# A change to a kernel

A Trainium2 kernel in Tile. Each change is traced through the code before it is run; then its result is given, and at the end why.

## The inputs

From the reference program:

~~~python
D_MODEL = 1024
BATCH = 1
SEQ = 256
DEPTH = 2
GRID_W = 64
CTX_LEN = 256
HEAD_DIM = 64
ROPE_BASE = 10000.0
Q_BLOCK = 128
NORM_EPS = 1e-6
LN_EPS = 1e-5
CONV_CH = D_MODEL // 2
CONV_WIDTH = 31
GQA_HEADS = (D_MODEL // 2) // HEAD_DIM
GQA_KV_HEADS = GQA_HEADS // 4
GQA_GROUP = GQA_HEADS // GQA_KV_HEADS
GQA_Q_W = GQA_HEADS * HEAD_DIM
GQA_KV_W = GQA_KV_HEADS * HEAD_DIM
EVEN_IN = 2 * CONV_CH + GQA_Q_W + 2 * GQA_KV_W
EVEN_MIX = CONV_CH + GQA_Q_W
DIFF_HEADS = D_MODEL // (2 * HEAD_DIM)
DIFF_V_DIM = 2 * HEAD_DIM
DIFF_QK_W = DIFF_HEADS * 2 * HEAD_DIM
ODD_IN = 3 * DIFF_QK_W
FFN_DIM = (7 * D_MODEL) // 2
N_EXPERTS = 8
TOP_K = 2
N_EVEN = (DEPTH + 1) // 2
N_ODD = DEPTH // 2
kernel_name = 'hybrid_conv_gqa_diffattn_moe_dit'
_drawn_inputs = setup_inputs
def setup_inputs(seed: int = 0) -> dict:
    key = jax.random.key(seed)
    ks = iter(jax.random.split(key, 32))
    f32 = jnp.float32
    D, F = D_MODEL, FFN_DIM
    def nrm(shape, scale):
        return jax.random.normal(next(ks), shape, f32) * scale
    def gain(shape):
        return 1.0 + nrm(shape, 0.02)
    return {
        'x': nrm((BATCH, SEQ, D), 1.0),
        'c': nrm((BATCH, D), 1.0),
        'ctx': nrm((BATCH, CTX_LEN, D), 1.0),
        'c_ctx': nrm((D,), 1.0),
        'ada_w': nrm((DEPTH, D, 6 * D), 0.5 * D ** -0.5),
        'ada_b': nrm((DEPTH, 6 * D), 0.02),
        'norm1_g': gain((DEPTH, D)),
        'norm2_g': gain((DEPTH, D)),
        'ev_w_in': nrm((N_EVEN, D, EVEN_IN), D ** -0.5),
        'ev_conv_w': nrm((N_EVEN, CONV_WIDTH, CONV_CH), CONV_WIDTH ** -0.5),
        'ev_ln_g': gain((N_EVEN, CONV_CH)),
        'ev_ln_b': nrm((N_EVEN, CONV_CH), 0.02),
        'ev_q_norm_g': gain((N_EVEN, HEAD_DIM)),
        'ev_k_norm_g': gain((N_EVEN, HEAD_DIM)),
        'ev_w_out': nrm((N_EVEN, EVEN_MIX, D), EVEN_MIX ** -0.5),
        'ev_ffn_wg': nrm((N_EVEN, D, F), D ** -0.5),
        'ev_ffn_wu': nrm((N_EVEN, D, F), D ** -0.5),
        'ev_ffn_wd': nrm((N_EVEN, F, D), F ** -0.5),
        'od_w_in': nrm((N_ODD, D, ODD_IN), D ** -0.5),
        'od_lam': nrm((N_ODD, 4, HEAD_DIM), 0.1),
        'od_subln_g': gain((N_ODD, DIFF_V_DIM)),
        'od_w_out': nrm((N_ODD, DIFF_HEADS * DIFF_V_DIM, D), (DIFF_HEADS * DIFF_V_DIM) ** -0.5),
        'od_router_w': nrm((N_ODD, D, N_EXPERTS), D ** -0.5),
        'od_moe_wg': nrm((N_ODD, N_EXPERTS, D, F), D ** -0.5),
        'od_moe_wu': nrm((N_ODD, N_EXPERTS, D, F), D ** -0.5),
        'od_moe_wd': nrm((N_ODD, N_EXPERTS, F, D), F ** -0.5),
        'final_norm_g': gain((D,)),
    }
def setup_inputs(seed=0):
    import zlib
    import numpy as np
    out = dict(_drawn_inputs(seed))
    spreads = {}
    factors = {'norm1_g': 5.401,
     'norm2_g': 3.923,
     'ev_ln_g': 8.0,
     'ev_ln_b': 8.0,
     'ev_q_norm_g': 8.0,
     'ev_k_norm_g': 8.0,
     'od_lam': 3.533,
     'od_subln_g': 8.0,
     'final_norm_g': 2.783}
    for name, (base, spread) in spreads.items():
        noise = np.random.default_rng([zlib.crc32(name.encode()), seed]).standard_normal(out[name].shape)
        drawn = base * np.exp(spread * noise) if base else spread * noise
        out[name] = __import__('jax').numpy.asarray(drawn.astype(out[name].dtype))
    for name, factor in factors.items():
        out[name] = (out[name] * factor).astype(out[name].dtype)
    return out
~~~

## The kernel

This version passes the check below. Parts that the changes do not touch are left out, as marked.

~~~python
import math
from contextlib import ExitStack
import numpy as np
import concourse.bass as bass
import concourse.tile as tile
from concourse import mybir
from concourse.masks import make_identity
F32 = mybir.dt.float32
F32R = mybir.dt.float32r
I32 = mybir.dt.int32
AF = mybir.ActivationFunctionType
OP = mybir.AluOpType
# ... lines 13 to 17 left out
class Stream:
    def __init__(self, nc, pool, source, order, raw):
# ... lines 20 to 23 left out
        self.tiles, self.left, self.parts = {}, {}, {}
        self.free = [(f"whi{i}", f"wlo{i}") for i in range(4)]
        self.home = set(self.free)
        self.slot = {}
# ... lines 28 to 30 left out
        if order is not None:
# ... lines 32 to 34 left out
    def start(self):
        if self.order is not None:
            self.pump()
    def more(self, tags):
        self.free += tags
        self.home |= set(tags)
    def fewer(self, tags):
        self.home -= set(tags)
        self.free = [t for t in self.free if t in self.home]
# ... lines 44 to 46 left out
    def once(self, pair):
        if self.order is not None:
            self.rawfree.append(tuple(pair))
            self.start()
    def load(self, key):
        whole = [t for t in self.rawfree if not isinstance(t, tuple) or key[0] != "ada"]
# ... lines 53 to 55 left out
        self.rawfree = [x for x in self.rawfree if x is not t]
# ... lines 57 to 68 left out
        self.tiles[key] = t
# ... lines 70 to 72 left out
    def pump(self):
        while self.next_dma < len(self.dmas):
# ... lines 75 to 77 left out
    def used(self, key, n=1):
# ... lines 79 to 81 left out
        if self.order is not None:
            self.pump()
    def raw(self, key):
        self.log.append(("n", key))
        if self.order is None and key not in self.tiles:
            self.load(key)
        assert key in self.tiles, key
        return self.tiles[key]
    def split(self, key, half):
        assert key in self.tiles, key
# ... lines 92 to 102 left out
        for i, x in enumerate(src):
            self.nc.scalar.copy(hi[:, i * n:(i + 1) * n], x)
        self.parts[key, half] = (hi, lo)
        self.slot[key, half] = tags
        self.pending.append((key, src, hi, lo))
    def low(self):
        while self.pending:
            key, src, hi, lo = self.pending.pop(0)
            n = 1024 // len(src)
            for i, x in enumerate(src):
# ... lines 113 to 115 left out
    def step(self, n=1):
        if self.order is None:
            return
        self.low()
        self.ticks += 1
        while n > 0 and self.free and self.next_split < len(self.splits):
            key, half = self.splits[self.next_split]
            if key not in self.tiles or self.ticks - self.born[key] < self.lag:
                return
            self.split(key, half)
            self.next_split += 1
            n -= 1
    def get(self, key, half):
        self.log.append(("s", key, half))
        if self.order is None:
            if key not in self.tiles:
                self.load(key)
            self.split(key, half)
            self.low()
        else:
            while (key, half) not in self.parts:
                k = self.splits[self.next_split]
                if k[0] not in self.tiles:
                    self.low()
                self.split(*k)
                self.next_split += 1
        if any(r[2] is self.parts[key, half][0] for r in self.pending):
            self.low()
        return self.parts[key, half]
    def done(self, key, *halves):
        for h in halves:
            self.parts.pop((key, h))
            tags = self.slot.pop((key, h))
            if tags in self.home:
                self.free.append(tags)
def build(nc, tc, a, out, order, dbg=None, stop=None):
    ctx = ExitStack()
    pool = ctx.enter_context(tc.tile_pool(name="sb", bufs=1))
    psum = ctx.enter_context(tc.tile_pool(name="ps", bufs=1, space=bass.MemoryType.PSUM))
    ctx.enter_context(tc.manual_schedule())
    def T(shape, name, dt=F32, tag=None, bufs=1):
        return pool.tile(shape, dt, name=name, tag=tag or name, bufs=bufs)
    PB = {"mm": 4, "tr": 2, "av": 1, "ad": 1}
    def PS(tag, shape=None):
        t = psum.tile([128, 512], F32, name=tag, tag=tag, bufs=PB[tag])
        return t
# ... lines 162 to 164 left out
    def SM(n, name="sm", dt=F32):
        return pool.tile([128, n], dt, name=name, tag=f"sm{n}_{dt}", bufs=12)
    dump = (lambda n, t: dbg(n, t)) if dbg else (lambda n, t: None)
    mm = nc.tensor.matmul
    def mm3(o, L, R, first, last):
        mm(o, L[0], R[0], start=first, stop=False)
        mm(o, L[0], R[1], start=False, stop=False)
        mm(o, L[1], R[0], start=False, stop=last)
    def parts(hi, lo, src):
        nc.scalar.copy(hi, src)
        nc.vector.tensor_tensor(lo, src, hi.bitcast(F32), op=OP.subtract)
    kview = lambda ap, n: ap.rearrange("(k p) n -> p k n", p=128)
    def source(key):
        kind = key[0]
        if kind == "ada":
            w, c, kk, width = a["ada_w"][key[1]], key[2], 8, 256
# ... lines 181 to 188 stand in the diff
            w = a["ev_w_out"][0] if key[1] == 0 else a["od_w_out"][0]
            return w[key[3] * 512:(key[3] + 1) * 512, key[2] * 512:(key[2] + 1) * 512].rearrange(
                "(k p) n -> p k n", p=128)
        if kind in ("fg", "fu"):
            w = a["ev_ffn_wg" if kind == "fg" else "ev_ffn_wu"][0]
            return w[:, key[1] * 256:(key[1] + 1) * 256].rearrange("(k p) n -> p k n", p=128)
        if kind == "fd":
            return a["ev_ffn_wd"][0][key[1] * 256:(key[1] + 1) * 256, :].rearrange("(k p) n -> p k n", p=128)
        if kind == "odin":
            c0 = key[1] * 1024 + key[2] * 256
            return a["od_w_in"][0][:, c0:c0 + 256].rearrange("(k p) n -> p k n", p=128)
        e, c, i = key[1:]
        if kind in ("g", "u"):
            w = a["od_moe_wg" if kind == "g" else "od_moe_wu"][0][e]
# ... lines 203 to 206 left out
    ws = Stream(nc, pool, source, order, raws)
# ... lines 208 to 267 left out
    def ada_half(l, m, half, native, tag="ad", evac="ad", ahead=True):
# ... lines 269 to 271 left out
        ps = PS(tag)
        for cb in range(2):
            key = ("ada", l, m * 4 + half * 2 + cb)
            o = ps[:, cb * 256:cb * 256 + 256]
            if native:
                r = ws.raw(key).rearrange("p (k n) -> p k n", k=8)
                for k in range(8):
                    mm(o[0:2], s32[:, k, :], r[:, k, :], start=k == 0, stop=k == 7)
                    if k == 3:
                        yield
                ws.used(key, 2)
                yield
            else:
                for h in range(2):
                    un = [x.rearrange("p (k n) -> p k n", k=4) for x in ws.get(key, h)]
                    for k in range(4):
                        for q in range(2):
                            mm(o, s4[:, h * 4 + k, :], un[q][:, k, :], start=h == 0 and k == 0 and q == 0,
                               stop=h == 1 and k == 3 and q == 1)
                    ws.done(key, h)
                    if ahead:
                        ws.step()
                    yield
        nr = 2 if native else 4
        row = W("row")
        nc.scalar.copy(row[0:nr], ps[0:nr])
        yield
        ps = PS(evac)
        for j in range(4):
            tr(ps[:, j * nr:(j + 1) * nr], row[0:nr, j * 128:(j + 1) * 128])
        yield
        j0 = half * 4
        b0 = l * 48 + m * 8 + j0
        bias = prmT[:, b0:b0 + 4].unsqueeze(2).to_broadcast([128, 4, 2])
        if native:
            nc.vector.tensor_tensor(t[:, j0:j0 + 4], ps[:, 0:8].rearrange("p (j s) -> p j s", j=4), bias, op=OP.add)
        else:
            nc.vector.tensor_reduce(t[:, j0:j0 + 4], ps[:, 0:16].rearrange("p (j h s) -> p j s h", j=4, h=2),
                                    op=OP.add, axis=AX.X)
            nc.vector.tensor_tensor(t[:, j0:j0 + 4], t[:, j0:j0 + 4], bias, op=OP.add)
        yield
    def ada(l, m, native):
        for half in range(2):
            yield from ada_half(l, m, half, native)
    def run(g, n=10 ** 9):
        for _ in range(n):
            try:
                next(g)
            except StopIteration:
                return False
        return True
    def norm_cols(l, which):
        g = prmT[:, 96 + 16 * which + 8 * l:96 + 16 * which + 8 * l + 8].unsqueeze(2).to_broadcast([128, 8, 2])
        A = T([128, 8, 2], f"nA{l}{which}")
        nc.vector.scalar_tensor_tensor(A, mod[l, 1 + 3 * which], 1.0, g, op0=OP.add, op1=OP.mult)
        return A, mod[l, 3 * which]
    def gates(l, m, ns, g):
        for s in range(ns):
            for h in range(2):
                p = PS("tr")
                for j in range(4):
                    c = mod[l, m][:, h * 4 + j, s:s + 1]
                    mm(p[:, j * 128:(j + 1) * 128], c.to_broadcast([128, 128]), ident, start=True, stop=True)
                nc.scalar.copy(g[s][:, h * 512:(h + 1) * 512], p)
                yield
    def powm(src, n, scale, eps):
        v = SM(n, "v")
        nc.vector.tensor_scalar(v, src, scale, eps, op0=OP.mult, op1=OP.add)
# ... lines 340 to 342 left out
    def rms_rows(ts, xn):
        ss, rs = {}, {}
        n = len(ts)
        for i in range(n + 2):
# ... lines 347 to 351 left out
            if i >= 2:
                nc.vector.tensor_scalar(xn[i - 2], X[ts[i - 2]], rs.pop(i - 2), None, op0=OP.mult)
            yield
# ... lines 355 to 357 left out
    def norm_T(xn, AB, hi, lo, dst=None, tags=("mm",)):
# ... lines 359 to 361 left out
        for k in range(8):
# ... lines 363 to 365 left out
            h = W("h", n * 128) if dst is None else dst[:, k]
            nc.scalar.activation(h[:, 0:256], p[:, 0:256], AF.Identity, scale=A[:, k, 0:1], bias=B[:, k, 0:1])
            if n > 2:
                nc.vector.tensor_scalar(h[:, 256:512], p[:, 256:512], A[:, k, 1:2], B[:, k, 1:2], op0=OP.mult,
                                        op1=OP.add)
            if hi is not None:
                if prev is not None:
                    parts(hi[:, k - 1, :], lo[:, k - 1, :], prev)
                prev = h
            yield
        if hi is not None:
            parts(hi[:, 7, :], lo[:, 7, :], prev)
    def norm_into(xn, AB, h, use):
        for k, _ in enumerate(norm_T(xn, AB, *h, tags=("tr", "tr", "av"))):
            ws.step()
# ... lines 381 to 384 left out
    def new_h(name):
        return (T([128, 8, 512], name + "hi", F32R, tag="hThi"), T([128, 8, 512], name + "lo", F32R, tag="hTlo"))
    xn = xn_tiles(4)
    run(rms_rows(range(4), xn))
    hT = new_h("hT")
# ... lines 390 to 392 left out
    def scaled(k):
        p = [PS("mm") for _ in range(2)]
# ... lines 395 to 397 left out
        nc.vector.tensor_scalar(scr[k][:, 256:512], p[1][:, 0:256], A[:, k, 1:2], None, op0=OP.mult)
    last = None
    for i in range(4):
        m, half = 1 - i // 2, i % 2
        cur = ada_half(0, m, half, i == 3, ("ad", "av")[i % 2], "tr", i < 2)
        for j in range(4):
            run(cur, 1)
            if last is not None:
                run(last, 1)
            if i == 2 and j == 3:
                nc.vector.scalar_tensor_tensor(A, mod[0, 1], 1.0, prmT[:, 96:104].unsqueeze(2).to_broadcast([128, 8, 2]),
                                               op0=OP.add, op1=OP.mult)
# ... lines 410 to 414 left out
    run(last)
    ws.step()
    ws.low()
    B = mod[0, 0]
    for k in range(8):
        for s in range(2):
            c = slice(s * 256, s * 256 + 256)
            nc.scalar.activation(hT[0][:, k, c], scr[k][:, c], AF.Identity, bias=B[:, k, s:s + 1])
            nc.vector.scalar_tensor_tensor(hT[1][:, k, c], scr[k][:, c], B[:, k, s:s + 1],
                                           hT[0][:, k, c].bitcast(F32), op0=OP.add, op1=OP.subtract)
        ws.step()
    dump("hT0", hT[0].bitcast(F32))
    if stop == "norm1":
        ctx.close()
        return ws
    ypad = T([128, 4, 2, 286], "ypad", tag="cA")
    for j in range(4):
        nc.gpsimd.memset(ypad[:, j, :, 0:15], 0.0)
        nc.gpsimd.memset(ypad[:, j, :, 271:286], 0.0)
    cw = T([128, 4, 31], "cw")
    p = PS("tr")
# ... lines 436 to 464 stand in the diff
                nc.vector.scalar_tensor_tensor(cacc[:, j], ypad[:, j, :, w:w + 256], cw[:, j, w:w + 1], cacc[:, j],
                                               op0=OP.mult, op1=OP.add)
                yield
            while (j, "done") not in cpool:
                yield
            nc.vector.tensor_tensor(cacc[:, j], cacc[:, j], cpool[j].rearrange("p (s n) -> p s n", s=2), op=OP.add)
            cpool[j, "added"] = True
            yield
    def conv_p():
        todo = [(j, w) for j in range(4) for w in range(31 - NP, 31)]
        prod = {}
        def product(i):
            j, w = todo[i]
            first = w == 31 - NP
            o = pool.tile([128, 512], F32, name="cp", tag="ptlo" if first else "pthi", bufs=2)
            nc.scalar.activation(o.rearrange("p (s n) -> p s n", s=2), ypad[:, j, :, w:w + 256], AF.Copy,
                                 scale=cw[:, j, w:w + 1])
            if first:
                cpool[j] = o
            prod[i] = o
# ... lines 485 to 491 stand in the diff
                nc.gpsimd.tensor_tensor(cpool[j], cpool[j], prod.pop(i), op=OP.add)
            if w == 30:
                cpool[j, "done"] = True
            yield
    convg, convp = conv_v(), conv_p()
    def conv_rest():
        while run(convg, 1):
            run(convp, 2)
# ... lines 500 to 521 stand in the diff
    for i, g in enumerate((gq, gk)):
        for t in range(2):
            nc.gpsimd.tensor_tensor(CG[:, i, t], ropc[:, 0, t], g, op=OP.mult)
            gv = g.rearrange("p (x h i) -> p x h i", x=2, h=2)
            sv = ropc[:, 1, t].rearrange("p (x h i) -> p x h i", x=2, h=2)
            ov = SG[:, i, t].rearrange("p (x h i) -> p x h i", x=2, h=2)
            for h in range(2):
                nc.gpsimd.tensor_tensor(ov[:, :, h, :], sv[:, :, h, :], gv[:, :, 1 - h, :], op=OP.mult)
    def rope(o, x, cos, sin, nh, tmp):
        x3 = x.rearrange("p (h d) -> p h d", d=64)
        o3 = o.rearrange("p (h d) -> p h d", d=64)
        t5 = tmp.rearrange("p (h x f i) -> p h x f i", h=nh, x=2, f=2)
        x5 = x.rearrange("p (h x f i) -> p h x f i", h=nh, x=2, f=2)
        s4_ = sin.rearrange("p (x f i) -> p x f i", x=2, f=2)
        for f in range(2):
            sb = s4_[:, :, f, :].unsqueeze(1).to_broadcast([128, nh, 2, 16])
# ... lines 538 to 544 stand in the diff
    un = [[t.rearrange("p (k n) -> p k n", k=4) for t in ws.get(("win", 3, 0), h)] for h in range(2)]
    def kv_proj(t):
        o = bkv[t // 2][:, (t % 2) * 256:(t % 2) * 256 + 256]
        for k in range(8):
            mm3(o, [x[:, k, t * 128:(t + 1) * 128] for x in hT], [x[:, k % 4, :] for x in un[k // 4]], k == 0, k == 7)
    def heads(ap):
        return ap.rearrange("p (h d) -> p h d", d=64)
    def rope_or_gain(t, i, nh, src, r, dst, xq, tmp):
        nc.vector.tensor_tensor(heads(xq), heads(src), r.unsqueeze(2).to_broadcast([128, nh, 64]), op=OP.mult)
        if t < 2:
            rope(dst, xq, CG[:, i, t], SG[:, i, t], nh, tmp)
        else:
            nc.vector.tensor_tensor(heads(dst), heads(xq), (gq, gk)[i].unsqueeze(1).to_broadcast([128, nh, 64]),
                                    op=OP.mult)
    kst, krs, qst, qrs = {}, {}, {}, {}
    def kv_a(t):
# ... lines 561 to 564 left out
        nc.vector.tensor_reduce(ss, heads(w[:, 0:128]), op=OP.add, axis=AX.X)
# ... lines 566 to 583 left out
    def q_proj(t):
        for k in range(8):
            mm3(bq[t], [x[:, k, t * 128:(t + 1) * 128] for x in hT], [x[:, k % 2, :] for x in un[k // 2]],
                k == 0, k == 7)
    def q_a(t):
        sq = W("sq")
        nc.scalar.activation(sq, bq[t], AF.Square)
        ss = SM(8)
        nc.vector.tensor_reduce(ss, heads(sq), op=OP.add, axis=AX.X)
        qst[t] = powm(ss, 8, 1.0 / 64, 1e-6)
    def q_b(t):
        qr = T([128, 512], "qr", tag=f"x{t}")
        xq, tmp = W("qn"), W("qt")
        rope_or_gain(t, 0, 8, bq[t], qst.pop(t), qr, xq, tmp)
        qrs[t] = qr
    def q_T(t):
# ... lines 600 to 603 left out
        def evac():
            for g in range(2):
                parts(qT[0][g][:, :, t * 128:(t + 1) * 128], qT[1][g][:, :, t * 128:(t + 1) * 128],
                      p[:, g * 256:(g + 1) * 256].rearrange("p (j n) -> p j n", j=2))
        return evac
    kv_proj(0)
    ws.step()
    conv(2, 1)
    kv_proj(1)
    kv_a(0)
    ws.step()
    conv(1, 1)
    kv_proj(2)
    kv_b(0)
    kv_a(1)
    ws.step()
    conv(1, 1)
# ... lines 621 to 630 stand in the diff
    q_proj(0)
    kv_b(3)
    conv(1, 0)
    q_a(0)
    kv_T(0)()
    conv(0, 1)
    q_b(0)
    conv(2, 1)
    q_proj(1)
    q_a(1)
    kv_T(2)()
    conv(0, 1)
    q_b(1)
    conv(2, 1)
    q_proj(2)
    q_a(2)
    q_T(0)()
# ... lines 648 to 658 stand in the diff
        e = q_T(2)
        yield
        e()
        e = q_T(3)
        yield
# ... lines 664 to 672 stand in the diff
                n -= 1
            else:
                fillers.pop(0)
    def row_max(sc):
        mx = SM(1, "mx")
        nc.vector.tensor_reduce(mx, sc, op=OP.max, axis=AX.X)
        nm = SM(1, "nm")
        nc.vector.tensor_scalar(nm, mx, -0.125, None, op0=OP.mult)
        return nm
    def row_exp(sc, nm):
        pt = pool.tile([128, 512], F32, name="p", tag="p", bufs=4)[:, :sc.shape[1]]
        sm = SM(1, "sum")
# ... lines 685 to 687 left out
    def ev_A(i):
# ... lines 689 to 691 left out
        st[i] = sc = PS("mm")[:, :nk]
        q = [qT[q][g][rs, (h // 2) % 2, t * 128:(t + 1) * 128] for q in range(2)]
        k = [kT[q][rs, g, 512 - nk:512] for q in range(2)]
        mm3(sc, q, k, True, True)
# ... lines 696 to 699 left out
    def ev_B(i):
# ... lines 701 to 703 left out
        nc.vector.tensor_scalar(pt, pt, r, None, op0=OP.mult)
    def ev_C(i):
        pt, _ = st[i]
# ... lines 707 to 717 left out
    av = {}
    def ev_D(u):
# ... lines 720 to 723 left out
        if j % 2 == 0:
            av[0] = PS("av")
        o = av[0][:, (j % 2) * 256:(j % 2) * 256 + 256]
        g = j // 2
        for b in range(nb):
            mm3(o, [vv[q][:, 4 - nb + b, g].rearrange("p u d -> p (u d)") for q in range(2)],
                [x[:, b, :] for x in hl], b == 0, b == nb - 1)
    def ev_E(u):
        t, h = units[2 * u]
        g = h // 4
        for s in range(2):
            rs = slice(s * 64, s * 64 + 64)
            src = av[0].rearrange("p (j s n) -> p s j n", j=2, s=2)[rs, s]
            parts(cat[0][rs, 4 + 2 * g:6 + 2 * g, t * 128:(t + 1) * 128],
                  cat[1][rs, 4 + 2 * g:6 + 2 * g, t * 128:(t + 1) * 128], src)
    yn = {}
    def conv_ln():
        yn[0] = T([128, 4, 512], "yn", tag="cA")
        mv = T([128, 4, 2], "mv")
        for t in range(4):
            p = PS("ad")
            for j in range(4):
                tr(p[:, j * 128:(j + 1) * 128], cacc[:, j, t // 2, (t % 2) * 128:(t % 2) * 128 + 128])
            yield
            nc.scalar.copy(yn[0][:, t], p)
            bs = SM(6, "bs")
            nc.vector.bn_stats(bs, p)
            nc.vector.bn_aggr(mv[:, t], bs)
            yield
        r = powm(mv[:, :, 1], 4, 1.0, 1e-5)
        yield
        for t in range(4):
            nc.vector.tensor_scalar(yn[0][:, t], yn[0][:, t], mv[:, t, 0:1], r[:, t:t + 1], op0=OP.subtract,
                                    op1=OP.mult)
    def conv_silu():
        for j in range(4):
# ... lines 760 to 764 left out
            parts(cat[0][:, j, :], cat[1][:, j, :], cs)
            yield
    ws.lag = 3
    lng = conv_ln()
    n = len(units)
    for i in range(n + 8):
# ... lines 771 to 774 left out
        if 2 <= i < n + 2:
            ev_exp(i - 2)
        if 3 <= i < n + 3:
            ev_B(i - 3)
        if 1 <= i < n + 1:
            ev_max(i - 1)
        if 5 <= i < n + 5:
            ev_parts(i - 5)
        u, odd = divmod(i - 7, 2)
        if i >= 7 and odd == 0 and u < n // 2:
            ev_D(u)
        if i >= 8 and odd == 1 and u % 2 == 1:
            ev_E(u)
# ... lines 788 to 798 stand in the diff
    conv_rest()
    run(lng)
    ws.lag = 0
    sil = conv_silu()
    def residual(t, c0, c1, ps, g, eng=None):
        tmp = pool.tile([128, 512], F32, name="tmp", tag="p", bufs=4)
        nc.vector.tensor_tensor(tmp, ps, g[t // 2][:, c0:c1], op=OP.mult)
        (eng or nc.gpsimd).tensor_tensor(X[t][:, c0:c1], X[t][:, c0:c1], tmp, op=OP.add)
    extra = [("b4", "b6")]
    ws.more(extra)
    for t in range(4):
        X[t] = T([128, 1024], f"x{t}")
        load_x(t)
    g = [T([128, 1024], f"gate2{i}", tag=f"b{i}") for i in range(2)]
    gg = gates(0, 2, 2, g)
    fillers += [ada_half(0, 5, 0, False)]
    run(sil, 1)
    xn = xn_tiles(4)
    rr = rms_rows(range(4), xn)
    def w_out(half_, kk, t, bank, un, first, last):
        for kt in range(2):
            k = kk * 2 + kt
            mm3(bank, [x[:, k, t * 128:(t + 1) * 128] for x in cat], [x[:, kt, :] for x in un],
                first and kt == 0, last and kt == 1)
    def w_out_w(half_, kk):
        return [t.rearrange("p (k n) -> p k n", k=2) for t in ws.get(("wout", 0, half_, kk // 2), kk % 2)]
    bo = [PS("mm") for _ in range(4)]
    for i, kk in enumerate((2, 3, 0, 1)):
        un = w_out_w(0, kk)
        for t in range(4):
            w_out(0, kk, t, bo[t], un, i == 0, i == 3)
        ws.done(("wout", 0, 0, kk // 2), kk % 2)
        ws.step()
        run(sil, 2)
        if i >= 1:
            run(gg, 2)
        fill(2)
    for t in range(4):
        residual(t, 0, 512, bo[t], g)
    fill(10 ** 6)
    uns = {kk: w_out_w(1, kk) for kk in (2, 3, 0, 1)}
    fillers += [ada_half(0, 5, 1, True)]
    for t in range(4):
        bank = PS("mm")
        for i, kk in enumerate((2, 3, 0, 1)):
            w_out(1, kk, t, bank, uns[kk], i == 0, i == 3)
            if t == 3:
                ws.done(("wout", 0, 1, kk // 2), kk % 2)
                ws.step()
        residual(t, 512, 1024, bank, g, nc.vector)
        run(rr, 1)
    run(rr)
    dump("cat", cat[0].bitcast(F32))
    for t in range(4):
        dump(f"x1_{t}", X[t])
# ... lines 854 to 857 left out
    fill(10 ** 6)
    h2 = new_h("h2")
    first = [PS("mm") for _ in range(2)]
    un0 = [[t.rearrange("p (k n) -> p k n", k=4) for t in ws.get(("fg", 0), h)] for h in range(2)]
    def use(k):
        for j in range(2):
            mm3(first[j], [t[:, k % 4, j * 128:(j + 1) * 128] for t in un0[k // 4]], [t[:, k, :] for t in h2],
# ... lines 865 to 867 left out
    fillers += [ada(1, m, False) for m in (1, 0, 2)]
    gg = gates(0, 5, 2, g)
    hid = {}
    def ffn_chunk(c):
        b = {}
        hi = lo = None
        if c < 14:
# ... lines 875 to 877 left out
            sg = {}
            for kind in ("fg", "fu"):
                lead = c == 0 and kind == "fg"
                if not lead:
                    un = [[t.rearrange("p (k n) -> p k n", k=4) for t in ws.get((kind, c), h)] for h in range(2)]
                for j in range(2):
                    p = first[j] if lead else PS("mm")
                    for k in range(0 if lead else 8):
                        mm3(p, [t[:, k % 4, j * 128:(j + 1) * 128] for t in un[k // 4]],
                            [t[:, k, :] for t in h2], k == 0, k == 7)
                    if j == 1:
                        ws.done((kind, c), 0, 1)
                    if kind == "fg":
                        sg[j] = pool.tile([128, 512], F32, name="silu", tag=("pthi", "ptlo")[j], bufs=2)
                        nc.scalar.activation(sg[j], p, AF.Silu)
                    else:
                        nc.vector.tensor_tensor(sg[j], p, sg[j], op=OP.mult)
                        parts(hi[:, j, :], lo[:, j, :], sg[j])
                    if c == 0:
                        run(gg, 1)
                    elif j == 0:
                        fill(1)
                    ws.step(1 + j)
        if c >= 1:
            hl = hid.pop(c - 1)
            un = [ws.get(("fd", c - 1), h) for h in range(2)]
            i = 0
            for t in range(4):
                for o in range(2):
                    p = PS(("tr", "tr", "av")[i % 3])
                    for f in range(2):
                        mm3(p, [x[:, f, t * 128:(t + 1) * 128] for x in hl],
                            [x[:, o * 512:(o + 1) * 512] for x in un[f]], f == 0, f == 1)
                    residual(t, o * 512, o * 512 + 512, p, g, nc.vector if c == 14 else None)
                    i += 1
                    if i in (2, 4):
                        ws.step()
                    if i == 6 or i == 3 and c % 3 == 0:
                        fill(1)
                if c == 14:
                    run(rr, 1)
            ws.done(("fd", c - 1), 0, 1)
            ws.step(2)
    for c in range(15):
        if c == 13:
            ws.fewer(extra)
# ... lines 924 to 927 left out
    fill(10 ** 6)
    for t in range(4):
        dump(f"x2_{t}", X[t])
# ... lines 931 to 933 left out
    run(rr)
    AB = norm_cols(1, 0)
    fillers += [ada(1, m, True) for m in (4, 3)]
    fill(2)
    h3 = new_h("h3")
# ... lines 939 to 941 left out
    def lam():
# ... lines 943 to 945 left out
        yield
        lt = W("lt", 128)
        lr = SM(2, "lr")
        for i in range(2):
            nc.vector.tensor_tensor(lt[:, 64 * i:64 * i + 64], lamb[:, 128 * i:128 * i + 64],
                                    lamb[:, 128 * i + 64:128 * i + 128], op=OP.mult)
        nc.vector.tensor_reduce(lr, lt.rearrange("p (i n) -> p i n", i=2), op=OP.add, axis=AX.X)
# ... lines 953 to 955 left out
        nc.vector.tensor_scalar(nlam, nlam, -LAM_INIT, None, op0=OP.add)
        nc.vector.tensor_scalar(gl, gl, 1.0 - LAM_INIT, None, op0=OP.mult)
        yield
    clock, plan = [0], {}
    def at(t, fn, frees=False):
        plan.setdefault(t, []).append((not frees, fn))
    def beat():
        for _, fn in sorted(plan.pop(clock[0], []), key=lambda e: e[0]):
# ... lines 964 to 968 left out
    def rotate(g, w, t0, src, t):
        r = turned[:, nturn[0] % 2]
        nturn[0] += 1
        def first():
# ... lines 973 to 977 left out
            else:
                nc.scalar.copy(r, src(None))
# ... lines 980 to 1000 left out
    def proj_w(g, w):
        return [[t.rearrange("p (k n) -> p k n", k=4) for t in ws.get(("odin", w, g), h)] for h in range(2)]
    def proj_mm(o, un, t, k):
        mm3(o, [x[:, k, t * 128:(t + 1) * 128] for x in h3], [x[:, k % 4, :] for x in un[k // 4]], k == 0, k == 7)
    def proj1(g, skip=False):
        for w, nt in ((0, 2), (1, 4), (2, 4)):
# ... lines 1007 to 1009 left out
            un = unk if lead else proj_w(g, w)
            for t in range(2 if lead else 0, nt):
                if t % 2 == 0:
                    b = PS("mm")
                for k in range(8):
                    proj_mm(b[:, (t % 2) * 256:(t % 2) * 256 + 256], un, t, k)
                if t == nt - 1:
                    ws.done(("odin", w, g), 0, 1)
                ws.step()
                if t % 2 == 1:
# ... lines 1020 to 1024 left out
                    else:
                        if w == 1 and t == 1:
                            k_tiles(g)
                        rotate(g, w, t - 1, lambda i, b=b: b if i is None else b[:, i * 256:i * 256 + 256],
                               clock[0] + 1 + lead)
                yield
    st1 = {}
    units1 = [(g, h, t) for g in range(4) for t in range(2) for h in range(2)]
    def od_A(J):
        g, h, t = units1[J]
        st1[J] = []
        for c in range(2):
            rs = slice(c * 64, c * 64 + 64)
            sc = PS("mm")
            mm3(sc, [x[rs, h * 256 + t * 128:h * 256 + t * 128 + 128] for x in q1(g)], [x[rs, h, :] for x in k1[g]],
# ... lines 1040 to 1044 left out
    def od_B(J):
# ... lines 1046 to 1049 left out
        nc.vector.tensor_tensor(r[:, 1:2], r[:, 1:2], nlam, op=OP.mult)
        nc.gpsimd.tensor_scalar(p0, p0, r[:, 0:1], 0.0, op0=OP.mult, op1=OP.add)
        st1[J] = (p0, p1, r)
    def od_B2(J):
        p0, p1, r = st1[J]
        nc.vector.scalar_tensor_tensor(p0, p1, r[:, 1:2], p0, op0=OP.mult, op1=OP.add)
# ... lines 1056 to 1066 left out
    def od_D(J):
        g, h, t = units1[J]
        hl = st1.pop(J)
        if J % 4 == 0:
            ob[0] = PS("av")
        o = ob[0][:, (J % 4) * 128:(J % 4) * 128 + 128]
        for b in range(4):
            mm3(o, [x[:, b * 128:(b + 1) * 128] for x in hl], [x[:, b, h * 128:(h + 1) * 128] for x in v1[g]],
                b == 0, b == 3)
    def od_norm(g):
# ... lines 1077 to 1079 left out
        nc.vector.tensor_reduce(ss, sq.rearrange("p (j n) -> p j n", j=4), op=OP.add, axis=AX.X)
        ob["r"] = powm(ss, 4, 1.0 / 128, 1e-6)
    def od_gain(g):
        ob["on"] = on = W("on")
        for j in range(4):
            nc.vector.scalar_tensor_tensor(on[:, j * 128:(j + 1) * 128], ob[0][:, j * 128:(j + 1) * 128],
                                           ob["r"][:, j:j + 1], gl, op0=OP.mult, op1=OP.mult)
    def od_turn(g):
        ob["t"] = p = PS("tr")
        for j in range(4):
            _, h, t = units1[j]
# ... lines 1091 to 1094 left out
    def plan_att(g, t0, offs):
        for j in range(4):
            J, s = 4 * g + j, t0 + offs[j]
            for d, f in enumerate((od_A, od_exp, od_B, od_B2, od_C, od_parts, od_D)):
                at(s + d, lambda f=f, J=J: f(J), f in (od_exp, od_parts))
        for d, f in enumerate((od_norm, od_gain, od_turn, od_out)):
            at(s + 7 + d, lambda f=f, g=g: f(g), f in (od_gain, od_out))
    unq, unk = proj_w(0, 0), proj_w(0, 1)
    bank = [PS("mm") for _ in range(4)]
# ... lines 1104 to 1108 left out
    ws.done(("odin", 0, 0), 0, 1)
# ... lines 1110 to 1118 left out
    for g in range(4):
        pg = proj1(g, g == 0)
        while run(pg, 1):
            beat()
            if 1 <= clock[0] <= 3:
                run(lm, 1)
            if clock[0] % 2:
                fill(1)
# ... lines 1127 to 1129 left out
    gate = [T([128, 1024], "gate2b", tag="b0")]
    gg = gates(1, 2, 1, gate)
    bo = {}
    def w_out1(half_, i, ts, un=None):
        un = un or w_out1_w(half_, i)
        for t in ts:
            for kt in range(2):
                k = i * 2 + kt
                mm3(bo[half_, t], [och[k // 4][:, k % 4, t * 128:(t + 1) * 128], ocl[:, k, t * 128:(t + 1) * 128]],
                    [x[:, kt, :] for x in un], k == 0, k == 7)
    def w_out1_w(half_, i):
        return [t.rearrange("p (k n) -> p k n", k=2) for t in ws.get(("wout", 1, half_, i // 2), i % 2)]
    def w_done(half_, i):
        ws.done(("wout", 1, half_, i // 2), i % 2)
        ws.step()
    for t in range(2):
        bo[0, t] = PS("mm")
# ... lines 1147 to 1151 left out
    while plan:
        beat()
        fill(1)
        if clock[0] == 40:
            spare("b4", "b5")
        if clock[0] == 43:
            spare("b1", "b3")
        if clock[0] == 49:
            spare("b6", "s4")
            for t in range(2):
                bo[1, t] = PS("mm")
        if clock[0] in (43, 45):
            run(gg, 1)
# ... lines 1165 to 1170 left out
    run(gg)
    spare("pthi", "pthi", "ptlo", "ptlo", bufs=2)
    for i in range(2):
        dump(f"och{i}", och[i].bitcast(F32))
# ... lines 1175 to 1179 left out
    un = w_out1_w(1, 3)
    for t in range(2):
        w_out1(1, 3, (t,), un)
        residual(t, 0, 512, bo[0, t], g)
    w_done(1, 3)
    for t in range(2):
        residual(t, 512, 1024, bo[1, t], g, nc.vector)
        run(rr, 1)
    for t in range(2):
        dump(f"x3_{t}", X[t])
# ... lines 1190 to 1192 left out
    run(rr)
    fill(10 ** 6)
    spare("x2", "x3")
    spare("p", "p", "p", "p", bufs=4)
    a15 = [ada_half(1, 5, i, True, "mm", "tr") for i in range(2)]
    run(a15[0], 4)
    AB = norm_cols(1, 1)
    lg = PS("av")
    ht = T([128, 8, 256], "ht", tag="cB")
    for _ in norm_T(xn, AB, None, None, ht):
        pass
    for t in range(2):
        for k in range(8):
            mm(lg[:, t * 8:t * 8 + 8], ht[:, k, t * 128:(t + 1) * 128], rw[:, k, :], start=k == 0, stop=k == 7)
    run(a15[0], 1)
    run(a15[1], 2)
    nhl = T([128, 2, 2, 1024], "nhl", F32R, tag="hThi")
    for t in range(2):
        nc.scalar.copy(nhl[:, 0, t], xn[t])
    L = T([128, 2, 8], "L")
    nc.vector.tensor_copy(L, lg[:, 0:16].rearrange("p (t e) -> p t e", t=2))
    revb = rev.unsqueeze(1).to_broadcast([128, 2, 8])
    def best(src, n):
# ... lines 1216 to 1219 left out
        nc.vector.tensor_tensor(e, e, revb, op=OP.mult)
# ... lines 1221 to 1226 left out
    nc.vector.scalar_tensor_tensor(L2, o1, -3.0e38, L, op0=OP.mult, op1=OP.add)
# ... lines 1228 to 1231 left out
    w1 = T([128, 2], "w1")
    nc.vector.tensor_scalar(w1, e2, 1.0, None, op0=OP.add)
    nc.vector.reciprocal(w1, w1)
    nc.vector.tensor_tensor(e2, e2, w1, op=OP.mult)
    comb = T([128, 2, 8], "comb")
    ctmp = T([128, 2, 8], "ctmp")
    nc.vector.tensor_tensor(comb, o1, w1.unsqueeze(2).to_broadcast([128, 2, 8]), op=OP.mult)
    nc.vector.tensor_tensor(ctmp, o2, e2.unsqueeze(2).to_broadcast([128, 2, 8]), op=OP.mult)
    nc.vector.tensor_tensor(comb, comb, ctmp, op=OP.add)
# ... lines 1241 to 1243 left out
    nc.vector.tensor_tensor(mask, o1, o2, op=OP.add)
    for t in range(2):
        nc.gpsimd.tensor_tensor(nhl[:, 1, t], xn[t], nhl[:, 0, t].bitcast(F32), op=OP.subtract)
    pp = PS("av")
    mm(pp[:, 0:8], U, mask[:, 0], start=True, stop=True)
    mm(pp[:, 8:16], ones, mask[:, 0], start=True, stop=False)
    mm(pp[:, 8:16], U, mask[:, 1], start=False, stop=True)
    mm(pp[:, 16:24], ones, mask[:, 0], start=True, stop=False)
    mm(pp[:, 16:24], ones, mask[:, 1], start=False, stop=True)
# ... lines 1253 to 1258 left out
    dump("comb", comb)
    dump("pos", pos)
    ya = [T([128, 1024], f"ya{t}", tag=f"x{2 + t}") for t in range(2)]
    hFp = T([128, 2, 2, 512], "hF", F32R, tag="cB")
    def one_hot(poscol, maskcol, tag):
        S = T([128, 2, 128], "S", F32R, tag=tag)
        for t in range(2):
            nc.vector.tensor_scalar(S[:, t], iota, poscol(t), maskcol(t), op0=OP.is_equal, op1=OP.mult)
# ... lines 1267 to 1272 left out
    def rows_of(S, q, hh):
        p = PS("tr")
        for k in range(4):
            o = p[:, k * 128:(k + 1) * 128]
            sl = slice((q * 4 + k) * 128, (q * 4 + k) * 128 + 128)
            for i, x in enumerate((nhl[:, 0], nhl[:, 1])):
                for t in range(2):
                    mm(o, x[:, t, sl], S[:, t], start=i == 0 and t == 0, stop=i == 1 and t == 1)
# ... lines 1281 to 1286 left out
    def gather(e):
# ... lines 1288 to 1290 left out
        yield
        for q in range(2):
            hh = W("hg").rearrange("p (k n) -> p k n", k=4)
            rows_of(S, q, hh)
            yield
# ... lines 1296 to 1299 left out
        yield
    steps = [(e, c) for e in range(NE) for c in range(7)]
    hF, outp, acc = {}, {}, {}
    def moe_up(i, between):
        e, c = steps[i]
        b = []
        for kind in ("g", "u"):
            p = PS("mm")
            b.append(p)
            for q in range(4):
                un = [t.rearrange("p (k n) -> p k n", k=2) for t in ws.get((kind, e, c, q // 2), q % 2)]
                for kt in range(2):
                    k = q * 2 + kt
                    mm3(p, [x[:, k, :] for x in xg[e]], [x[:, kt, :] for x in un], k == 0, k == 7)
                ws.done((kind, e, c, q // 2), q % 2)
                ws.step()
            if kind == "g":
                between()
                side()
        sg = W("sg2")
        nc.scalar.activation(sg, b[0], AF.Silu)
        nc.vector.tensor_tensor(sg, b[1], sg, op=OP.mult)
        side()
        return sg
    def moe_t(i, sg):
        p = PS("tr")
        for f in range(4):
            tr(p[:, f * 128:(f + 1) * 128], sg[:, f * 128:(f + 1) * 128])
# ... lines 1328 to 1330 left out
    def moe_down(i, fs=range(4)):
        e, c = steps[i]
        if c == 0 and 0 in fs:
            acc[e] = (PS("av"), PS("ad"))
        hl = hF[i]
        for f in fs:
            un = ws.get(("d", e, c, f // 2), f % 2)
            for o in range(2):
                mm3(acc[e][o], [x[:, f * 128:(f + 1) * 128] for x in hl], [x[:, o * 512:(o + 1) * 512] for x in un],
                    c == 0 and f == 0, c == 6 and f == 3)
            ws.done(("d", e, c, f // 2), f % 2)
            ws.step()
# ... lines 1343 to 1350 left out
    def combine(hl, PT, col, first):
        for t in range(2):
            for o in range(2):
                p = PS("tr")
                for q in range(2):
                    mm(p, PT[:, t * 128:(t + 1) * 128], hl[q][:, o * 512:(o + 1) * 512], start=q == 0, stop=q == 1)
                y = ya[t][:, o * 512:(o + 1) * 512]
                if first:
                    nc.vector.tensor_scalar(y, p, col(t), None, op0=OP.mult)
                else:
                    nc.vector.scalar_tensor_tensor(y, p, col(t), y, op0=OP.mult, op1=OP.add)
                yield
    gate5, fgain = [None], []
    def base():
# ... lines 1365 to 1368 left out
        yield from gates(1, 5, 1, gate5)
        for t in range(2):
            dump(f"ya_{t}", ya[t])
            nc.gpsimd.tensor_tensor(ya[t], ya[t], gate5[0], op=OP.mult)
            nc.gpsimd.tensor_tensor(X[t], X[t], ya[t], op=OP.add)
    def add_to_x(hl, PT, col):
        for t in range(2):
            for o in range(2):
                p = PS("tr")
                for q in range(2):
                    mm(p, PT[:, t * 128:(t + 1) * 128], hl[q][:, o * 512:(o + 1) * 512], start=q == 0, stop=q == 1)
                c = slice(o * 512, o * 512 + 512)
                tmp = W("last")
                nc.vector.scalar_tensor_tensor(tmp, p, col(t), gate5[0][:, c], op0=OP.mult, op1=OP.mult)
                nc.vector.tensor_tensor(X[t][:, c], X[t][:, c], tmp, op=OP.add)
                yield
    run(gather(0))
# ... lines 1386 to 1388 left out
    run(a15[0])
    ws.step(4)
    jobs = [a15[1]]
    def side():
        while jobs and not run(jobs[0], 1):
# ... lines 1394 to 1396 left out
    for i in range(n):
# ... lines 1398 to 1410 left out
        elif i:
            moe_down(i - 1)
    e = NE - 1
    run(add_to_x(outp.pop(e), PTs.pop(e), lambda t: comb[:, t, e:e + 1]))
    def final():
# ... lines 1416 to 1420 left out
        for t in range(2):
            nc.vector.scalar_tensor_tensor(ya[t], X[t], rs[t], fgain[0], op0=OP.mult, op1=OP.mult)
# ... lines 1423 to 1427 left out
    with tc.If(cnt > 128):
        with tc.For_i(0, NE, 1) as ei:
# ... lines 1430 to 1432 left out
            for nm, src in (("pos", pos), ("mask", mask), ("comb", comb)):
                x = T([128, 2, 8], "x_" + nm, tag="L2")
                nc.vector.tensor_tensor(x, src, oh.unsqueeze(1).to_broadcast([128, 2, 8]), op=OP.mult)
                y = T([128, 2], "y_" + nm)
                nc.vector.tensor_reduce(y, x, op=OP.add, axis=AX.X)
                cols[nm] = y
            nc.vector.tensor_scalar(cols["pos"], cols["pos"], -128.0, None, op0=OP.add)
# ... lines 1440 to 1442 left out
            hh = T([128, 8, 128], "hg2", tag="b0")
            for q in range(2):
                rows_of(S, q, hh[:, q * 4:q * 4 + 4])
            ac = (PS("av"), PS("ad"))
            def wsrc(name, r0, r1, c0, c1):
                w = a[name][0]
                return w[bass.ds(ei, 1), r0:r1, c0:c1].rearrange("o (k p) n -> p (o k) n", p=128)
            rot = [0]
            def rawt(name, r0, r1, c0, c1):
                s = wsrc(name, r0, r1, c0, c1)
# ... lines 1453 to 1457 left out
            for c in range(7):
                b = []
                for nm in ("od_moe_wg", "od_moe_wu"):
                    p = PS("mm")
# ... lines 1462 to 1466 left out
                sg = W("sg3")
# ... lines 1468 to 1515 left out
        ws = build(nc, tc, aps, out, order, (lambda n, t: dbg(nc, n, t)) if dbg else None, stop)
    return nc, ws.log
def kernel(**inputs):
# ... lines 1519 to 1521 left out
    _, order = make(arrays, None)
    nc, _ = make(arrays, order)
    r = run_bass_kernel_spmd(nc, [{f"in_{n}_dram": v for n, v in arrays.items()}], core_ids=[0])
    return r.results[0]["out_0_dram"]
~~~

## The check

Each version is built for the chip and then run in the instruction-level simulator with its race detector on. The run must end, and the outputs must be finite and agree with the reference within bounds. A version can fail by a data race, a semaphore race, a deadlock, NaN or inf, wrong values, a read of memory that it has not written, or a refusal by the build. The simulator fills memory that was never written with NaN and refuses most reads of bytes that still belong to an earlier tile. Tile gives a tile its slot at its first write; tiles of one tag take their slots in the order in which the code first writes them, while other ready work may be reordered; a deadlock over slots is found when the kernel is built. The race detector takes semaphore waits and drains, with what follows from them, as order. Queue order serves between TensorE's matmuls and transposes, except in the row-tile case below; on another engine it does not order a compute instruction's write after an earlier compute instruction's read, whatever the distance. It also counts as data races, when nothing orders them, two engines on one PSUM bank and 32-partition quadrant, reads included; two matmuls from different row tiles of one tiling mode into one bank and quadrant; and two Pool instructions in which different Q7 cores both read or both write the same 16 partitions, the cores being counted from each operand's start partition. A wait on an engine's compute instruction covers its earlier compute instructions. Most reads of SBUF or PSUM bytes last written under another tensor's name are refused, padding included.

## Change 1, to the kernel above

~~~diff
--- before.py
+++ after.py
@@ -181,8 +181,9 @@
             return w[:, c * 256:(c + 1) * 256].rearrange("(k p) n -> p k n", p=128)
         if kind == "win":
             w = a["ev_w_in"][0]
-            if key[1] == 3:
-                return w[:, 1536:1792].rearrange("(k p) n -> p k n", p=128)
+            if key[1] != 2:
+                c0 = key[1] * 512 + key[2] * 256
+                return w[:, c0:c0 + 256].rearrange("(k p) n -> p k n", p=128)
             return w[key[2] * 512:(key[2] + 1) * 512, key[1] * 512:(key[1] + 1) * 512].rearrange(
                 "(k p) n -> p k n", p=128)
         if kind == "wout":
@@ -436,29 +437,14 @@
     for j in range(4):
         tr(p[:, j * 128:j * 128 + 31], cwn[:, j * 128:(j + 1) * 128])
     nc.vector.tensor_copy(cw, p.rearrange("p (j w) -> p j w", j=4)[:, :, 0:31])
-    a02 = ada(0, 2, False)
-    def ag(col, banks):
-        for i in range(4):
-            un = [t.rearrange("p (k n) -> p k n", k=2) for t in ws.get(("win", col, i // 2), i % 2)]
-            for kt in range(2):
-                k = i * 2 + kt
-                for j in range(4):
-                    mm3(banks[j], [t[:, kt, j * 128:(j + 1) * 128] for t in un], [t[:, k, :] for t in hT],
-                        k == 0, k == 7)
-            ws.done(("win", col, i // 2), i % 2)
-            ws.step()
-            if col == 0:
-                run(a02, 3)
-    ba = [PS("mm") for _ in range(4)]
-    ag(0, ba)
-    for j in range(4):
-        nc.scalar.copy(ypad[:, j, :, 15:271], ba[j].rearrange("p (s n) -> p s n", s=2))
-    run(a02)
     cacc = T([128, 4, 2, 256], "cacc", tag="cB")
     NP = 18
     cpool = {}
+    ready = set()
     def conv_v():
         for j in range(4):
+            while j not in ready:
+                yield
             nc.vector.tensor_scalar(cacc[:, j], ypad[:, j, :, 0:256], cw[:, j, 0:1], None, op0=OP.mult)
             yield
             for w in range(1, 31 - NP):
@@ -485,7 +471,8 @@
         product(0)
         for i, (j, w) in enumerate(todo):
             if i + 1 < len(todo):
-                while todo[i + 1][1] == 31 - NP and todo[i + 1][0] >= 2 and (todo[i + 1][0] - 2, "added") not in cpool:
+                j1, w1 = todo[i + 1]
+                while w1 == 31 - NP and (j1 not in ready or j1 >= 2 and (j1 - 2, "added") not in cpool):
                     yield
                 product(i + 1)
             if w > 31 - NP:
@@ -500,22 +487,53 @@
     def conv(p, v):
         run(convp, p)
         run(convg, v)
-    bg = [PS("tr"), PS("tr"), PS("av"), PS("ad")]
-    un = [[t.rearrange("p (k n) -> p k n", k=2) for t in ws.get(("win", 1, i // 2), i % 2)] for i in range(4)]
-    for j in range(4):
-        for k in range(8):
-            mm3(bg[j], [t[:, k % 2, j * 128:(j + 1) * 128] for t in un[k // 2]], [t[:, k, :] for t in hT],
+    def ag_w(kind, jj):
+        return [[t.rearrange("p (k n) -> p k n", k=4) for t in ws.get(("win", kind, jj), h)] for h in range(2)]
+    def ag_mm(o, un, j, ks):
+        for k in ks:
+            mm3(o, [t[:, k % 4, (j % 2) * 128:(j % 2) * 128 + 128] for t in un[k // 4]], [t[:, k, :] for t in hT],
                 k == 0, k == 7)
-            if j == 3 and k % 2:
-                ws.done(("win", 1, k // 4), k // 2 % 2)
-                ws.step()
+    def gated(j, pa, pg):
         sg = W("sg")
-        nc.scalar.activation(sg, bg[j], AF.Sigmoid)
+        nc.scalar.activation(sg, pg, AF.Sigmoid)
         y = ypad[:, j, :, 15:271]
-        nc.vector.tensor_tensor(y, y, sg.rearrange("p (s n) -> p s n", s=2), op=OP.mult)
-        if j:
-            conv(3, 2)
-    dump("ypad", ypad)
+        nc.vector.tensor_tensor(y, pa if pa is not None else y, sg.rearrange("p (s n) -> p s n", s=2), op=OP.mult)
+        ready.add(j)
+    spares = [("b0", "b1"), ("b2", "b3")]
+    ws.more(spares)
+    ba = [PS("mm") for _ in range(4)]
+    una, ung = [[], []], [[], []]
+    for k in range(8):
+        if k % 4 == 0:
+            for i, u in enumerate((una, ung)):
+                u[k // 4] = [t.rearrange("p (k n) -> p k n", k=4) for t in ws.get(("win", i, 0), k // 4)]
+        for i, u in enumerate((una, ung)):
+            for j in range(2):
+                ag_mm(ba[2 * i + j], u, j, (k,))
+        if k == 3:
+            ws.done(("win", 0, 0), 0)
+            ws.done(("win", 1, 0), 0)
+        ws.step()
+    for i in range(2):
+        ws.done(("win", i, 0), 1)
+    for j in range(2):
+        gated(j, ba[j].rearrange("p (s n) -> p s n", s=2), ba[2 + j])
+    def ag1():
+        for i in range(2):
+            u = ag_w(i, 1)
+            for j in (2, 3):
+                o = PS("ad")
+                ag_mm(o, u, j, range(4))
+                yield
+                ag_mm(o, u, j, range(4, 8))
+                if j == 3:
+                    ws.done(("win", i, 1), 0, 1)
+                yield
+                if i == 0:
+                    nc.scalar.copy(ypad[:, j, :, 15:271], o.rearrange("p (s n) -> p s n", s=2))
+                else:
+                    gated(j, None, o)
+    ag2 = ag1()
     CG = T([128, 2, 2, 64], "CG")
     SG = T([128, 2, 2, 64], "SG")
     half = lambda ap, h: ap.rearrange("... (x h i) -> ... x h i", x=2, h=2)[..., h, :]
@@ -538,7 +556,6 @@
             nc.vector.tensor_tensor(t5[:, :, :, f, :], x5[:, :, :, 1 - f, :], sb, op=OP.mult)
         nc.vector.tensor_tensor(o3, x3, cos.unsqueeze(1).to_broadcast([128, nh, 64]), op=OP.mult)
         nc.vector.tensor_tensor(o, o, tmp, op=OP.add)
-    qT = [[T([128, 2, 512], f"q{q}{g}", F32R, tag=f"b{q * 2 + g}") for g in range(2)] for q in range(2)]
     kT = [T([128, 2, 512], f"k{q}", F32R, tag=f"b{4 + q}") for q in range(2)]
     vv = [T([128, 4, 2, 2, 64], f"v{q}", F32R, tag=f"b{6 + q}") for q in range(2)]
     bkv = [PS("tr"), PS("tr")]
@@ -621,10 +638,12 @@
     kv_proj(3)
     kv_b(1)
     kv_a(2)
+    ws.fewer(spares)
     ws.done(("win", 3, 0), 0, 1)
-    bq = [PS("av"), PS("ad"), PS("mm"), PS("mm")]
+    bq = [PS("av"), PS("mm"), PS("mm"), PS("mm")]
     un = [[t.rearrange("p (k n) -> p k n", k=2) for t in ws.get(("win", 2, i // 2), i % 2)] for i in range(4)]
     ws.low()
+    qT = [[T([128, 2, 512], f"q{q}{g}", F32R, tag=f"b{q * 2 + g}") for g in range(2)] for q in range(2)]
     conv(1, 1)
     kv_b(2)
     kv_a(3)
@@ -648,11 +667,13 @@
     conv(0, 1)
     q_b(2)
     conv(2, 1)
-    q_proj(3)
+    for k in range(8):
+        mm3(bq[3], [x[:, k, 384:512] for x in hT], [x[:, k % 2, :] for x in un[k // 2]], k == 0, k == 7)
+        if k % 2:
+            ws.done(("win", 2, k // 4), k // 2 % 2)
+            ws.step()
     q_a(3)
     q_T(1)()
-    for i in range(4):
-        ws.done(("win", 2, i // 2), i % 2)
     def q_last():
         q_b(3)
         yield
@@ -664,9 +685,9 @@
         e()
         yield
     qlast = q_last()
-    cat = new_h("cat")
+    cat = []
     st = {}
-    fillers = [ada(0, 4, True), ada(0, 3, True)]
+    fillers = [ada(0, 2, True), ada(0, 4, True), ada(0, 3, True)]
     def fill(n):
         while n > 0 and fillers:
             if run(fillers[0], 1):
@@ -788,11 +809,17 @@
         run(qlast, 1)
         ws.step()
         conv(2, 1 + i % 2)
-        if i >= 5:
-            fill(1)
+        if i < 9:
+            run(ag2, 1)
+        elif not cat:
+            run(ag2)
+            cat[:] = new_h("cat")
+        if i >= 9:
+            fill(2 if i >= 16 and i % 3 == 0 else 1)
         if i >= 32:
             conv_rest()
             run(lng, 2)
+    dump("ypad", ypad)
     dump("qT", qT[0][0].bitcast(F32))
     dump("kT", kT[0].bitcast(F32))
     dump("cathi", cat[0].bitcast(F32))
~~~

### Trace

1. The diff, hunk by hunk.
 - `source`: "win" kinds 0 and 1 become 1024x256 column blocks, as kind 3 already was. Kind 2 keeps its 512x512 blocks.
 - Conv block: `ag`, `a02` and the early ypad fill go. `ready` gates `conv_v` and `product`.
 - New `ag_w`, `ag_mm`, `gated`, `ag1`: stream spares b0..b3, four "mm" banks, then "ad" banks one at a time. The writes to ypad are spread out.
 - `qT` (tags b0..b3) is created after `ws.fewer(spares)`. `bq` takes av and three mm.
 - `q_proj(3)` is unrolled with `done` and `step`.
 - `cat` (tags hThi, hTlo) is created at i = 9. `fillers` gains `ada(0, 2, True)`.
 - Loop: `run(ag2, 1)` for i < 9; `fill` starts at 9 with extra steps; the dump moves.

2. Are the new columns right? EVEN_IN is 1024 + 512 + 256 = 1792. Kind 3 gives c0 = 1536, ending at 1792. Kinds 0 and 1 give 0, 256 and 512, 768. Each is [128, 8, 256], two halves of 4x256 = 1024 elements, matching `k=4` in `ag_w`. Block jj = 1 with j = 2, 3 reads columns 0..127 and 128..255, which are channels 256..511. The indices hold.

3. First part of the gate: `ba[0..1]` are kind 0 and `ba[2..3]` kind 1. Each bank gets k = 0..7 once, start at 0, stop at 7. `gated` reads `pa` from PSUM and `sg` from SBUF, so only one tensor input comes from PSUM, which the Trainium skill's PSUM page permits. ypad is fp32 SBUF, and its borders come from the memset. This closes.

4. Can a spare b0..b3 still hold a weight that `q_proj(3)` reads after `q_T(0)()` writes qT? Take the four home pairs filled by win (0,0) and (1,0) in both halves. Steps k = 0 and 1 give the two spare pairs to win 3 halves 0 and 1. After the `done` calls at k = 3 the home pairs go to win (2,0), and after the loop to win (2,1). If two home pairs are idle at the start, steps 0 and 1 take them, and win 3 again gets the spares at k = 2 and 3. The last reader of win 3 is `kv_proj(3)`, before `fewer`, and the `done` does not put the spares back. The pop inside `split` and the lag at this point are left out. By the printed lines this closes.

5. `q_proj(3)`: the `done` calls at k = 1, 3, 5, 7 name (2,0)h0, (2,0)h1, (2,1)h0, (2,1)h1, each after its second k. The steps then split (0,1)h0, h1, (1,1)h0, h1, the order in which `ag1` gets them. Closed.

6. `ag1` has two yields per j, two j per kind, two kinds: 8 yields. Runs at i = 0..8 are nine, and the ninth executes `gated(3, ...)`. The four "ad" tiles are opened one after another, each read before the next. No `fill` runs before 9, and `bq` no longer holds "ad". Closed.

7. `cat` reuses the hT slots. The last hT read is by `ag1` at i = 7. `cat` exists at i = 9. The first `ev_E` needs i - 7 = 2u + 1 with u = 1, so i = 10. The list is filled in place, so the closures see it. Closed.

8. Convolution: j = 2 and 3 wait on `ready`, and the product wait tests `j1 not in ready` before any ypad read. By i = 8 all four are ready, and `conv_rest` at i = 32 can finish. Only then does `yn` take tag cA. Closed.

9. "ad" has one slot: `PB = {"mm": 4, "tr": 2, "av": 1, "ad": 1}`. Both `ada_half` and `conv_ln` use `PS("ad")`. Can they overlap? A native half yields at k == 3 and after `ws.used` for each of two cb (4), then after the row copy, after the transposes and after the bias add: 7. One `ada` is 14 yields. Before the change, 28 yields were consumed at i = 5..32, one per trip, so both adas had ended their PSUM work when `run(lng, 2)` first ran at i = 32, after `fill(1)`.

10. Counting now: three adas are 42 yields. Trips i = 9..32 are 24, plus one extra at 18, 21, 24, 27, 30: 29 by the end of the fill at i = 32. Yields 1..14 are `ada(0, 2)`, 15..28 are `ada(0, 4)`, and 29 is the first yield of `ada(0, 3)`. That resumption calls `ps = PS(tag)` with "ad" and issues matmuls k = 0..3 of cb 0, then stops. Matmuls k = 4..7, all of cb 1, and `nc.scalar.copy(row[0:nr], ps[0:nr])` are still to come.

11. The same trip goes on: `conv_rest()`, then `run(lng, 2)`. `conv_ln` does `p = PS("ad")` and writes four transposes into it. This is the next tile of the tag and needs the only slot, whose holder has later accesses: the remaining matmuls of `ada(0, 3)`, issued from i = 33 on the same TensorE queue behind these transposes. The Trainium skill's TensorE page says matmuls start and complete in program order; only weight loads are pulled ahead. The transposes wait for the release, and the release waits for matmuls behind them.

12. Could scheduling undo the cycle? The kernel enters `tc.manual_schedule()`, so issue follows the code. Could lines left out move the count? Lines 269 to 271 open `ada_half`; the `norm` loop's pattern of four runs of `cur` and then four of `last` fits seven yields. An extra yield there would raise the total, leaving a filler unfinished at i = 32 all the same. Lines 771 to 774 are four lines, the room for the `ev_A` and `ev_C` calls. The overlap stands.

13. Weighing: weights, spares, qT, cat and ypad close. The single "ad" bank is requested by `conv_ln` while `ada(0, 3)` holds it half accumulated, on every schedule that keeps code order. The forecast is a slot deadlock found while building.

Verdict before the run: it deadlocks (chance of passing: 12 in 100).

### Result

The version deadlocked.

~~~text
DeadlockException: Deadlock detected!
Tile ad_2331 (needed by I-2332, InstMatmult from kernel.py::251) is waiting for a slot of tag 'ad' (without tag= or offset=, a tile's tag is its name) of pool 'ps' (bufs=1); all of that tag's slots are held by ad_2323.
If the tiles on a line above must be live at the same time, raise bufs= for their tag or give some of them another tag.
  line 1549, in kernel: _, order = make(arrays, None)
  line 1542, in make: with tile.TileContext(nc) as tc:
~~~

## Trying a fix

Steps 9 to 11 found this fault. ad_2331, with I-2332 as its first transpose, is likely the first bank of conv_ln; ad_2323 is the bank that the third ada holds half accumulated at i = 32. Pool ps has bufs=1 for 'ad', so the repair must exhaust fillers before lng starts. The moved ypad dump follows yn in cA and needs the same care.

~~~diff
--- before.py
+++ after.py
@@ -814,11 +814,11 @@
         elif not cat:
             run(ag2)
+            dump("ypad", ypad)
             cat[:] = new_h("cat")
         if i >= 9:
-            fill(2 if i >= 16 and i % 3 == 0 else 1)
+            fill(2 if i < 32 else 10 ** 6)
         if i >= 32:
             conv_rest()
             run(lng, 2)
-    dump("ypad", ypad)
     dump("qT", qT[0][0].bitcast(F32))
     dump("kT", kT[0].bitcast(F32))
~~~

Two yields per trip from i = 9 give 46 by i = 31, against 42 needed, and the unbounded fill at i = 32 covers any remainder. No ada then holds 'ad' when conv_ln opens it. New risks are earlier raw loads and the second build with a real order, where the split order and the spares b0 to b3 were hidden by this deadlock. These rest partly on left-out lines, but the printed order favours a pass. Chance of passing: 77 in 100.

The patched version passed the check.

The run confirms that with two yields per trip the fillers no longer hold `ad` when `conv_ln` takes it; it was simulated, not run on a chip. The patch cures the fault and gives up the change's pacing, ending the fillers by trip 29. "the repair must exhaust fillers" is too strong: it is enough that no filler holds an `ad` tile with accesses still to come whenever `conv_ln` opens one. At i = 32 the unbounded fill likely finds nothing, and no run tested the moved dump alone.

## Why change 1 failed

The deciding rule is that, where each engine's issue follows the code, a tile of a one-slot tag must have no access still to come on the same engine's queue behind the first write of that tag's next tile. It comes from `"ad": 1` in `PB`, `tc.manual_schedule()` and the build's message. Before the change, two fillers of 14 yields each ended exactly at the trip in which `conv_ln` first ran, its call coming after `fill(1)`.

On a chip. The build stops while the instructions are being ordered, so no program exists and nothing reaches a chip.

The trace in hindsight. The forecast was right. Steps 9 to 11 decided it, and recounted, their numbers hold, as do the 8 yields of `ag1` and the first `ev_E` at i = 10. Step 4 rested on the left-out slot pop and lag, and step 12 guessed at the left-out opening of `ada_half` and at the calls in the loop. Step 8 did not weigh the moved `dump("ypad", ypad)`: in the change it stands after the loop, where `yn` has already taken the slot of `cA`. It does nothing when no `dbg` is given. The first result settles the doubt in step 12 as to whether the overlap survives scheduling, but the build stopped there. The patched version passed with the weight spares, the writes to ypad and the place of `cat` as the change made them, so these hold under the check as well.

To carry over. When a generator that holds a single-slot PSUM tile across yields is added to a filler list or moved to other trips, count its yields up to each trip in which another user of that tag opens a tile. Check that no tile with accesses still to come holds the slot there; for a tag with more slots, check that such tiles do not hold all of them.
